# A change to a kernel

A Trainium2 kernel in raw Bass. Each change is traced through the code before it is run; then its result is given, and at the end why.

## The inputs

From the reference program:

~~~python
D_MODEL = 1024
BATCH = 1
SEQ = 1024
DEPTH = 1
N_HEADS = 8
HEAD_DIM = 64
ATT_WIDTH = N_HEADS * HEAD_DIM
PATTERNS = ((128, 1), (512, 4), (2048, 16))
SSM_GROUPS = 16
SSM_GROUP_CH = 16
SSM_WIDTH = SSM_GROUPS * SSM_GROUP_CH
SSM_STATE = 64
D_FF = 2048
CONV_W = 3
IN_WIDTH = 3 * ATT_WIDTH + SSM_WIDTH + 2 * D_MODEL
EPS = 1e-6
NEG_INF = -1e30
CHUNK = 128
A_GROUPS = 8
A_WIDTH = 512
A_HEAD = A_WIDTH // A_GROUPS
B_WIDTH = 512
CONV_WIDTH = 3
C_WIDTH = 512
POOL_WINDOWS = (2, 4, 8, 16)
C_GROUP = C_WIDTH // len(POOL_WINDOWS)
IN_TOTAL = 3 * A_WIDTH + 4 * B_WIDTH + 2 * C_WIDTH + 3 * D_MODEL
RMS_EPS = 1e-6
LN_EPS = 1e-5
_first_inputs = second_inputs
_narrow_inputs = second_inputs
_drawn_inputs = setup_inputs
def setup_inputs(seed=0):
    out = dict(first_inputs(seed))
    for name, value in second_inputs(seed + 1).items():
        if name != "x":
            out[name + "_2"] = value
    return out
def setup_inputs(seed=0):
    import zlib
    import numpy as np
    out = dict(_drawn_inputs(seed))
    spreads = {}
    factors = {'g_mix': 8.0,
     'b_gate': 8.0,
     'a_re': 64.0,
     'a_im': 46.8,
     'log_dt': 55.544,
     'b_re': 64.0,
     'b_im': 57.88,
     'c_re': 64.0,
     'c_im': 58.752,
     'b_glu': 8.0,
     'g_ffn': 5.034,
     'b_conv': 7.328}
    for name, (base, spread) in spreads.items():
        noise = np.random.default_rng([zlib.crc32(name.encode()), seed]).standard_normal(out[name].shape)
        drawn = base * np.exp(spread * noise) if base else spread * noise
        out[name] = __import__('jax').numpy.asarray(drawn.astype(out[name].dtype))
    for name, factor in factors.items():
        out[name] = (out[name] * factor).astype(out[name].dtype)
    return out
~~~

## The kernel

This version passes the check below. Parts that the changes do not touch are left out, as marked.

~~~python
from contextlib import ExitStack, contextmanager
import numpy as np
import concourse.bass as bass
from concourse import mybir
ACT = mybir.ActivationFunctionType
ALU = mybir.AluOpType
F32 = mybir.dt.float32
F32R = mybir.dt.float32r
P = 128
T = 1024
D = 1024
KD = D // P
HALF = 512
NB = 256
# ... lines 15 to 28 left out
QB = T // P
# ... lines 30 to 39 left out
NS, NPRE = NF + N_P - N_S, 7
SLOTS = (4, 5, 6, 0, 1, 2, 3)
T_ORDER = (2, 0, 1, 3)
UNITS = ([(kind, 0, p) for p in range(1, 8) for kind in ("fa", "fv")]
         + [("gate", g, j) for g in range(2) for j in range(4)]
         + [("xc", 0, 0), ("zc", 0, 0), ("gate", 2, 0), ("xc", 0, 1), ("gate", 2, 1), ("zc", 0, 1), ("gate", 2, 2)]
         + [(kind, 0, p) for p in range(2) for kind in ("u", "z")]
         + [(kind, 0, p) for p in range(2) for kind in ("xb", "cg", "bg", "zb")]
         + [("gate", 2, 3)])
KIND = [u[0] for u in UNITS]
UNIT_OF = {u: n for n, u in enumerate(UNITS)}
SG_AT, POOL_AT, WST_AT = (NF + 5, NF + 6, NF + 7, NF + 8), (NF + 10, NF + 11, NF + 14, NF + 15), NF + 1
# ... lines 52 to 58 stand in the diff
ADA_DONE = 1
S5_PE = dict(cct_done=1, drive_done=2, taps_done=4, bu_ready=5, local_done=7, y_done=8, glu_done=10)
S5_DVE = dict(lrdt_ready=1, angle_ready=2, zeros_ready=3, krylov_ready=4, ct_ready=6, read_out_ready=7, bu_read=8, x_ready=10, y_read=11, y_gated=13, y_low=15)
S5_ACT = dict(dt_ready=1, turn_ready=3, drive_ready=4, taps_ready=6, yc_ready=7, y_active=9, sig_ready=11, y_high=13)
def unit_of(i):
    return N_F + i if i < NF else N_S + i - NF
def blocks_before(n):
    return min(max(n - N_F, 0), NF) + min(max(n - N_S, 0), NS - NF)
def units_before(n):
    n -= blocks_before(n)
    return 2 * n if n <= N_PROJ else 30 + 4 * (n - N_PROJ) if n <= N_OUT else 2 * n + 8
def splits_before(n):
# ... lines 71 to 75 left out
ROWS_A = dict(b_ada=48, g_mix=8, b_gate=16, g_ffn=8, b_conv=16, c=8, a_re=8, a_im=8, d_skip=2, b_glu=2,
# ... lines 77 to 91 left out
class Steps:
    def __init__(self, eng, sem):
        self.eng, self.sem, self.base, self.n = eng, sem, 0, 0
    def __call__(self, ins):
        ins.then_inc(self.sem, 1)
        self.n += 1
        self.eng.wait_ge(self.sem, self.base + self.n)
# ... lines 99 to 121 left out
def build(nc, a, out):
    ctx = ExitStack()
    with ctx:
# ... lines 125 to 131 left out
        w_h = at("w_h", [P, 2, KD, NB], 64 * kib, F32R)
        w_l = at("w_l", [P, 2, KD, NB], 80 * kib, F32R)
# ... lines 134 to 188 left out
        diag = at("diag", [P, QB, P], 192 * kib)
# ... lines 190 to 262 left out
        NH = QB
# ... lines 264 to 284 left out
        names = """vec_in const_in late_in g_row_in dve act colt colt_read c_ready consts_ready tr
            h_ready h_out ada_done mod_ready mod_read sq_ready sq_used std_ready rstd_ready t_ready hi_ready
            u_ready w_high w_half w_split gemm us_ready gate_read s5_pe s5_dve s5_act s5_store u_in s5_load qkv_read staged s_ready sm_ready
            p_ready pt0 pt1 ptc0 ptc1 pv o_ready otr oh_ready ot_ready proj_read mix_ready mh_ready
            merged_ready out_read acc_ready silu_ready a_read v_read fh_ready f_ready down_read
            sums_ready ada_summed ada_half first_half gate_sig y_spill y_in head0 ptshort diag_ready wst_done wst_ready wst_masked v2_read vn_ready sg_done sg_read
            pooled pool_done cp_ready mc_ready m2_high m2_ready s5_in mod2_ready passed
            ln_var ln_std y_ready otr2 ostd orow
            prod_done sum_done w7_high w7_done p_copied q_done r_done c_done c11_act c11_dve g2_sig u_act z_act x_used
            op_high op_low t_sum t_high t_low hs_sq hs_used r1_done sig_used p_read x2_scaled""".split()
        s = {n: ctx.enter_context(nc.semaphore(n)) for n in names}
        def pair(name, n=2):
            return [ctx.enter_context(nc.semaphore(f"{name}{i}")) for i in range(n)]
        ada_in, w_in_, ws_in = pair("ada_in"), pair("w_in"), pair("ws_in")
        gate_out, gate_back = pair("gate_out"), pair("gate_back")
# ... lines 300 to 306 stand in the diff
        h2_back = (s["y_in"], 64), (s["y_spill"], 64), (s["vec_in"], 16 * (len(ROWS_A) + len(ROWS_B)))
        hs_in, sg_in, op_in, g2_out, sig_in = x_in[0:3], x_in[3], ada0_in[4], ada0_in[0:2], ada0_in[2:4]
        sg_out, out_a, out_b, out_c = c_in, dt_in, h_back[0], h_back[1]
        def again(count):
            return 16 + count
        def beyond(sem, count):
            return sem[0], sem[1] + count
        op_ready = (op_in, again(64)), beyond(f_in[0], 64 + 32 + 32), (op_in, again(64 + 32))
        at_a, n_a = places(ROWS_A)
        at_b, n_b = places(ROWS_B)
        assert n_a == P
        def col_a(name, j=0, n=1):
# ... lines 319 to 324 left out
        def slot(i):
            return ps[:, i, :]
# ... lines 327 to 379 left out
        def _(sp):
            sp.dma_start(ident[:], a["k_ident"]).then_inc(s["const_in"], 16)
            sp.dma_start(c_row[:], a["c"].flatten().rearrange("(r p) -> r p", p=P)).then_inc(c_in, 16)
            for t in range(0, QB, 2):
                sp.dma_start(x_tok[:, t:t + 2, :], a["x"][0].rearrange("(t p) d -> p t d", p=P)[:, t:t + 2, :])\
                  .then_inc(x_in[t // 2], 16)
            for t, rr in enumerate((ROWS_A, ROWS_B)):
                for name, r0 in places(rr)[0].items():
                    v = a[name]
                    v = v.flatten() if len(v.shape) > 1 else v
                    sp.dma_start(rows[r0:r0 + rr[name], t, :],
                                 v.rearrange("(r p) -> r p", p=P)).then_inc(s["vec_in"], 16)
            sp.dma_start(log_dt[:], a["log_dt"][0].partition_broadcast(P)).then_inc(dt_in, 16)
# ... lines 393 to 405 stand in the diff
            sp.dma_start(h_d.rearrange("c p t -> p c t"), h_t[:]).then_inc(s["h_out"], 16)
            for m, name in enumerate(("b_re", "b_im")):
                sp.dma_start(b_in[:, m], a[name][0].rearrange("(t g) n c -> (g n) t c", g=2)).then_inc(s["s5_in"], 16)
            for m, name in enumerate(("c_re", "c_im")):
                for copy in range(2):
                    sp.dma_start(cc[:, m, :, copy, :], a[name][0].rearrange("(h g) c n -> (g c) h n", h=2))\
                      .then_inc(s["s5_in"], 16)
            sp.dma_start(w_glu[:], a["w_glu"][0].rearrange("(k p) n -> p k n", p=P)).then_inc(s["s5_in"], 16)
            for sem in [s[n] for n in RAISED] + gate_out:
                sp.sem_inc(sem, AHEAD)
            def load(n, k, name, col, row=0, kc=KD):
                if N_F <= n - 2 < N_D or N_S <= n - 2 < N_P:
# ... lines 418 to 468 left out
            def head(h):
# ... lines 470 to 476 left out
            def values_of(pair):
                sp.dma_start(v_st[:, pair % 2], v_d[:, :, P * pair:P * pair + P].rearrange("t p n -> p t n"))\
                  .then_inc(v_in[pair % 2], 16)
# ... lines 480 to 495 left out
            for h in range(2):
                head(h)
# ... lines 498 to 512 left out
            for pair in range(2):
                values_of(pair)
            load_gate(1)
            load_gate(2)
            for t in range(NT):
# ... lines 518 to 524 left out
                if t in (NT // 4 + 1, NT // 2 + 1):
                    pair = t // (2 * NH) + 1
                    sp.wait_ge(s["pv"], AHEAD + 2 * NH * (pair - 1))
                    for k in range(2):
                        sp.wait_ge(qkv_out[k], 16 * (KA + 2))
                    values_of(pair)
# ... lines 531 to 537 left out
                if t % NH == 5 and h < HEADS:
                    sp.wait_ge(s["s_ready"], NH * (h - 1))
                    sp.wait_ge(s["sm_ready"], AHEAD + NH * (h - 1))
                    head(h)
# ... lines 542 to 660 left out
            def operand_out(x, c, n, rows, done, high, low):
                for hl, count in enumerate((high, low)):
# ... lines 663 to 740 left out
            sp.dma_start(g_row[:], a["final_g_2"].partition_broadcast(P)).then_inc(s["g_row_in"], 16)
# ... lines 742 to 749 left out
        def _(pool):
            nc.gpsimd.memset(ones[:], 1.0).then_inc(s["consts_ready"], 1)
            nc.gpsimd.memset(eps_rms[:], RMS_EPS).then_inc(s["consts_ready"], 1)
            nc.gpsimd.memset(eps_sq[:], RMS_EPS * RMS_EPS).then_inc(s["consts_ready"], 1)
            nc.gpsimd.memset(c_one[:], 0.0).then_inc(s["consts_ready"], 1)
            nc.gpsimd.memset(one_of[:], 0.0).then_inc(s["consts_ready"], 1)
            pool.wait_ge(s["consts_ready"], 5)
            for m in range(2):
                nc.gpsimd.memset(one_of[:, m, 2 + m:3 + m], 1.0).then_inc(s["consts_ready"], 1)
            def split(n, k, landed, before=None, kc=KD, landed_ssm=None):
# ... lines 760 to 763 left out
                if before is not None:
                    pool.wait_ge(s["gemm"], before)
                pool.sem_inc(s["passed"], 1)
                for half, done in enumerate((s["w_half"], s["w_split"])):
                    c = slice(half * kc // 2, (half + 1) * kc // 2)
                    nc.gpsimd.tensor_scalar(w_h[:, k, c, :], src[:, c, :], 1.0, None, ALU.mult).then_inc(s["w_high"], 1)
                    pool.wait_ge(s["w_high"], 2 * splits_before(n) + half + 1)
                    nc.gpsimd.tensor_tensor(w_l[:, k, c, :], src[:, c, :],
                                            w_h[:, k, c, :].bitcast(F32), ALU.subtract).then_inc(done, 1)
            def split_half(n, half, high, done):
                k, c = n % 2, slice(half * KD // 2, (half + 1) * KD // 2)
                nc.gpsimd.tensor_scalar(w_h[:, k, c, :], raw[:, k, c, :], 1.0, None, ALU.mult).then_inc(s["w_high"], 1)
                pool.wait_ge(s["w_high"], high)
                nc.gpsimd.tensor_tensor(w_l[:, k, c, :], raw[:, k, c, :],
                                        w_h[:, k, c, :].bitcast(F32), ALU.subtract).then_inc(done, 1)
# ... lines 779 to 788 left out
            def stage(h):
# ... lines 790 to 794 left out
                stage_step(nc.gpsimd.tensor_tensor(q2[other, e, :], q2[other, e, :].bitcast(F32),
                                                   k_hh[other, e, :].bitcast(F32), ALU.subtract))
                stage_step(nc.gpsimd.tensor_scalar(q2[own, e, :], q2[own, e, :].bitcast(F32), 1.0, None, ALU.mult))
                stage_step(nc.gpsimd.tensor_scalar(k_hh[:, e, :], k.bitcast(F32), 1.0, None, ALU.mult))
                stage_step(nc.gpsimd.tensor_tensor(k, k.bitcast(F32), k_hh[:, e, :].bitcast(F32), ALU.subtract))
# ... lines 800 to 817 left out
            def unit_weights(i):
# ... lines 819 to 830 left out
                nc.gpsimd.tensor_tensor(sum2[:], sum1[:], w11, ALU.subtract).then_inc(s["sum_done"], 1)
                nc.gpsimd.tensor_tensor(w21, w11, w21, ALU.subtract).then_inc(s["sum_done"], 1)
                pool.wait_ge(s["sum_done"], 4 * i + 3)
                for o, x in enumerate((sum2[:], w11, sum1[:], w22, w21, w12, w12)):
                    if o == 6:
                        pool.wait_ge(s["w7_done"], NPRE * i + 6)
                        nc.gpsimd.tensor_tensor(w12, w12, sum2[:], ALU.subtract).then_inc(s["sum_done"], 1)
                        pool.wait_ge(s["sum_done"], 4 * i + 4)
                    pool.wait_ge(s["w7_high"], NPRE * i + o + 1)
                    nc.gpsimd.tensor_tensor(w7_l[:, SLOTS[o]], x, w7_h[:, SLOTS[o]].bitcast(F32), ALU.subtract)\
# ... lines 841 to 877 left out
        def _(pe):
            def product_half(dst, k, cg, kc, high, low, th, kw=0, rest=None, each=None, base=0, after={}):
                tok = slice(HALF * th, HALF * th + HALF)
                for c in range(kc):
                    if rest is not None and c == kc // 2:
                        split_done(rest)
                    if each is not None:
                        pe.wait_ge(each, base + c + 1)
                    for p, (w, x) in enumerate(((w_h, high), (w_h, low), (w_l, high))):
                        last = nc.tensor.matmul(dst[:, tok], w[:, k, kw + c, P * cg:P * cg + P], x[:, c, tok],
                                                start=(c == 0 and p == 0), stop=(c == kc - 1 and p == 2))
                    if c in after:
                        after[c]()
                return last
            def product(dst, k, cg, kc, high, low, kw=0, rest=None, each=None):
                for th in range(2):
                    last = product_half(dst, k, cg, kc, high, low, th, kw, None if th else rest, None if th else each)
                return last
            def product_pair(slots, k, kc, high, low, ready, base=0, split=None, head=None):
                for c in range(kc):
                    if split is not None and c == 0:
                        pe.wait_ge(s["w_half"], split + 1)
                    if split is not None and c == kc // 2:
# ... lines 901 to 913 stand in the diff
                                                    start=(c == 0 and p == 0), stop=(c == kc - 1 and p == 2),
                                                    skip_group_check=True)
                        if c == kc - 1 and i % 2:
                            last.then_inc(s["gemm"], 1)
            def rows_chunk(dst, k, t0, t, c):
                tok = slice((t0 + t) * P, (t0 + t + 1) * P)
                for p, (w, x) in enumerate(((w_h, act_h), (w_h, act_l), (w_l, act_h))):
                    last = nc.tensor.matmul(dst[:, NB * t:NB * t + NB], x[:, c, tok], w[:, k, c, :],
                                            start=(c == 0 and p == 0), stop=(c == KD - 1 and p == 2),
                                            skip_group_check=True)
                return last
            def rows_half(dst, k, t0, th):
                for t in (2 * th, 2 * th + 1):
                    for c in range(KD):
                        last = rows_chunk(dst, k, t0, t, c)
# ... lines 929 to 944 left out
            def gate_part(i):
# ... lines 946 to 953 left out
                for c in range(KD // 2 * part, KD // 2 * part + KD // 2):
                    for p, (w, x) in enumerate(((w_h, act_h), (w_h, act_l), (w_l, act_h))):
# ... lines 956 to 992 left out
            def s5_local():
                pe.wait_ge(s["s5_load"], 16 * CHUNK)
                pe.wait_ge(s["s5_dve"], S5_DVE["bu_read"] + 1)
                for g in range(GROUPS):
                    last = nc.tensor.matmul(slot(1 + g % 2)[:, NCH * (g // 2):NCH * (g // 2) + NCH], toep[:, g, :], u_c[:, g, :],
                                            start=(g // 2 % 4 == 0), stop=False, skip_group_check=True)
                last.then_inc(s["s5_pe"], 1)
            def s5_out():
                pe.wait_ge(s["s5_dve"], S5_DVE["read_out_ready"])
                pe.wait_ge(s["s5_dve"], S5_DVE["x_ready"])
                for g in range(GROUPS):
                    j = g // 2
                    for m in range(2):
                        last = nc.tensor.matmul(slot(1 + g % 2)[:, NCH * j:NCH * j + NCH],
                                                read_out[group_rows(g), m, j].rearrange("p t c -> p (t c)"),
                                                s5[group_rows(g), 6 + m, NCH * j:NCH * j + NCH],
                                                start=False, stop=(m == 1), skip_group_check=True)
                    if g >= GROUPS - 2:
                        last.then_inc(s["s5_pe"], 1)
            pe.wait_ge(s["const_in"], 16)
            pe.wait_ge(c_in, 16)
            nc.tensor.transpose(slot(3)[:, 0:KD], c_row[:], ident[0:KD, 0:KD]).then_inc(s["colt"], 1)
            for t in range(QB):
# ... lines 1016 to 1018 left out
                if t >= 4:
                    pe.wait_ge(s["h_ready"], t - 3)
                for c in range(KD):
                    last = nc.tensor.transpose(slot(t % 4)[:, P * c:P * c + P], x_tok[:, t, P * c:P * c + P], ident[:])
                last.then_inc(s["tr"], 1)
            def statistics(x, adds, dst, th):
                pe.wait_ge(s["sq_used"], adds)
                for b in range(4):
                    last = nc.tensor.matmul(dst[:, b:b + 1], x[:, HALF * th + P * b:HALF * th + P * b + P], ones[:, 0:1],
                                            start=True, stop=True)
                last.then_inc(s["sums_ready"], 1)
            def everywhere(count, dst, d):
                pe.wait_ge(s["diag_ready"], count)
                return nc.tensor.matmul(dst, ones[:], d.rearrange("p b t -> p (b t)"), start=True, stop=True)
            def ada(dst, part):
                for cg in range(2):
                    last = nc.tensor.matmul(dst[:, cg:cg + 1], part[:, P * cg:P * cg + P], ones[:, 0:1], start=True, stop=True)
# ... lines 1036 to 1062 stand in the diff
            last.then_inc(s["ada_done"], 1)
            product_pair((0, 1), 0, KD, act_h, act_l, s["u_ready"], split=0, head=s["head0"])
            pe.wait_ge(s["s5_in"], 16 * 7)
            s5_columns()
            pe.wait_ge(s["us_ready"], 1)
            pe.wait_ge(s["mod_read"], 1)
            def glu():
                pe.wait_ge(s["s5_act"], S5_ACT["y_active"] + 1)
                for o in range(2):
                    for th in range(2):
                        tok = slice(HALF * th, HALF * th + HALF)
                        for c in range(2):
                            last = nc.tensor.matmul(slot(2 + o)[:, tok], w_glu[:, c, P * o:P * o + P], yg[:, c, tok],
# ... lines 1076 to 1083 left out
            def scores(t):
# ... lines 1085 to 1091 left out
                for c0 in range(0, n, HALF):
                    w = min(HALF, max(2 * P, n - c0))
                    for k in (k_hh, k_ll):
                        last = nc.tensor.matmul(slot(t % 2)[:, c0:c0 + w], q2[:, e, P * qb:P * qb + P],
                                                k[:, e, c0:c0 + w], start=(k is k_hh), stop=(k is k_ll))
# ... lines 1097 to 1114 left out
            def values(t):
                h, qb = tiles[t]
                pair = h // 2
# ... lines 1118 to 1122 left out
                if t % (2 * NH) == 0:
                    pe.wait_ge(v_in[pair % 2], 16 * (pair // 2 + 1))
# ... lines 1125 to 1128 left out
                for b in range(qb + 1):
                    last = nc.tensor.matmul(dst[:, 0:HD], src[:, P * b:P * b + P],
                                            v_st[:, pair % 2, b, HD * (h % 2):HD * (h % 2) + HD],
# ... lines 1132 to 1169 left out
            for j in range(KA):
                split_done(N_PROJ + j)
                for cg in range(2):
# ... lines 1173 to 1177 left out
                    first = s["ot_ready"] if j == 0 and cg == 0 else None
                    product(slot(2 * cg), (N_PROJ + j) % 2, cg, KA, o_h, o_l, each=first).then_inc(s["gemm"], 1)
# ... lines 1180 to 1186 left out
            for th in range(2):
                for u in range(4):
# ... lines 1189 to 1194 left out
                    if th and u == 1:
                        after[2] = lambda: everywhere(2, slot(3)[:, 0:HALF], diag_a[:, 0]).then_inc(s["rstd_ready"], 1)
                    product_half(slot(u), 1 - u // 2, u % 2, KD, act_h, act_l, th, after=after)\
                        .then_inc(s["gemm"] if th else s["first_half"], 1)
            def seventh(n, o, bank, high, low, first, ready=None):
                pe.wait_ge(s["w7_done"], NPRE * n + o + 1)
                for c in range(KD // 2):
                    if ready is not None:
                        pe.wait_ge(s["t_low"], (16 if n >= NF else 0) + 4 * c + ready)
                    for p, (w, x) in enumerate(((w7_h, high), (w7_h, low), (w7_l, high))):
                        last = nc.tensor.matmul(bank_of(n, bank), w[:, SLOTS[o], c, :], x(c),
                                                start=(first and c == 0 and p == 0), stop=(c == KD // 2 - 1 and p == 2),
                                                skip_group_check=True)
# ... lines 1208 to 1276 left out
            product_half(slot(1), 1, 1, KD, act_h, act_l, 0, after={
                4: lambda: everywhere(3, slot(3)[:, 0:HALF], diag_a[:, 1]).then_inc(s["rstd_ready"], 1)})
# ... lines 1279 to 1286 left out
            def down_half(dst, q, cg, k, th, rest=None, after={}):
                tok = slice(HALF * th, HALF * th + HALF)
                for c in range(K2):
                    if rest is not None and c == K2 // 2:
                        split_done(rest)
                    high, low = down_operand(q, c, tok)
                    for p, (w, x) in enumerate(((w_h, high), (w_h, low), (w_l, high))):
# ... lines 1294 to 1313 left out
            def spread(count, dst, d):
                everywhere(count, dst, d).then_inc(s["rstd_ready"], 1)
            for th in range(2):
                for u in range(4, KD):
# ... lines 1318 to 1328 left out
                    elif u == 5:
                        after[2] = lambda: spread(4, slot(1)[:, 0:HALF], diag_b)
# ... lines 1331 to 1335 left out
            def rows_tile(h, b, t, c):
                tok = slice((4 * h + t) * P, (4 * h + t + 1) * P)
                for p, (w, x) in enumerate(((w_h, act_h), (w_h, act_l), (w_l, act_h))):
                    last = nc.tensor.matmul(rows_of(h, b, t), x[:, c, tok], w[:, 1 - b, c, :],
                                            start=(c == 0 and p == 0), stop=(c == KD - 1 and p == 2),
                                            skip_group_check=True)
# ... lines 1342 to 1358 left out
            spread(5, slot(3)[:, HALF:T], diag_f)
# ... lines 1360 to 1384 left out
            def branch_product(m, cg):
                dst = slot(2 * (m % 2) + cg)
                for th in range(2):
                    for c in range(K2):
                        high, low = operand(m // 4, c, th)
                        for p, (w, x) in enumerate(((w_h, high), (w_h, low), (w_l, high))):
# ... lines 1391 to 1394 left out
            for m in range(12):
# ... lines 1396 to 1409 left out
                if m == 10:
                    for th in range(2):
                        last = everywhere(6, slot(1)[:, HALF * th:HALF * th + HALF], diag_e[:, 4 * th:4 * th + 4])
                    last.then_inc(s["rstd_ready"], 1)
# ... lines 1414 to 1430 left out
            def last_columns(t):
                pe.wait_ge(s["y_ready"], AHEAD + (5 if t < 2 else LAST_C + t - 1))
                for c in range(KD):
                    tok = slice(t * P, (t + 1) * P)
                    for p, (w, x) in enumerate(((w_h, act_h), (w_h, act_l), (w_l, act_h))):
# ... lines 1436 to 1455 left out
        def _(act):
# ... lines 1457 to 1460 left out
            act.wait_ge(s["consts_ready"], CONSTS)
# ... lines 1462 to 1466 left out
            act.wait_ge(s["consts_ready"], CONSTS)
# ... lines 1468 to 1485 left out
            def norm_high(before, tok, buf, shift, after={}, first=None, place=None):
                for c in range(KD):
                    act.wait_ge(s["t_ready"], before + c + 1)
                    dst, src = act_h[:, c, tok], buf(c)
                    if first is not None and c == 0:
                        dst, src = act_h[:, c, first], src[:, first]
                    if place is not None:
# ... lines 1493 to 1501 left out
            norm_high(0, slice(0, T), lambda c: nrm[:, c % 2, :], lambda c: mod[:, c:c + 1], first=slice(HALF, T))
# ... lines 1503 to 1624 left out
            def square(c, th=None):
                tok = slice(0, T) if th is None else slice(HALF * th, HALF * th + HALF)
# ... lines 1627 to 1667 left out
            def part(n, i, func, sem, dst=None):
                if i == 0:
                    act.wait_ge(s["prod_done"], NPRE * n + 6)
                    act.wait_ge(s["r_done"], n + 1)
                    A.activation(dst if dst is not None else quad(n, 0), bank_of(n, "a"), func).then_inc(s["c11_act"], 1)
# ... lines 1673 to 1675 left out
                A.activation(dst if dst is not None else quad(n, i), quad(n, i), func).then_inc(sem, 1)
# ... lines 1677 to 1768 left out
            def square2(c, th=None):
                tok = slice(0, T) if th is None else slice(HALF * th, HALF * th + HALF)
                act.wait_ge(s["down_read"], AHEAD + 24 + c + 1 + (4 if th else 0))
                A.activation(slot(c % 4)[:, tok] if c else acc[:], h_t[:, c, tok], ACT.Square).then_inc(s["sq_ready"], 1)
            def h_out2(half):
                act.wait_ge(s["down_read"], AHEAD + 24 + (12 if half else 4))
                act.dma_start(x2_d[4 * half:4 * half + 4].rearrange("c p t -> p c t"), h_t[:, 4 * half:4 * half + 4, :])\
                   .then_inc(x2_out[half], 16)
# ... lines 1777 to 1799 left out
            for b in range(KD // 2):
                sums_high(1, b)
                if b == 0:
                    act.wait_ge(x2_out[1], 16)
# ... lines 1804 to 1818 left out
            for n in range(NF, NS):
# ... lines 1820 to 1841 left out
                sem = s[{"gate": "g2_sig", "u": "u_act"}.get(kind, "z_act")]
# ... lines 1843 to 1850 left out
                elif func is not None:
                    part(n, 0, func, sem, place(0))
                    part(n, 3, func, sem, place(3))
                    part(n, 2, func, sem, place(2))
                next_high(n, 6)
                if func is not None:
                    part(n, 1, func, sem, place(1))
# ... lines 1858 to 1863 left out
            act.wait_ge(s["rstd_ready"], 6)
# ... lines 1865 to 1877 left out
        def _(dve):
            v = nc.vector
            step = Steps(dve, s["dve"])
            for t in range(QB):
                dve.wait_ge(s["tr"], t + 1)
                v.tensor_copy(h_t[:, :, P * t:P * t + P], slot(t % 4).rearrange("p (c t) -> p c t", c=KD)).then_inc(s["h_ready"], 1)
            dve.wait_ge(s["colt"], 2)
            step(v.tensor_copy(cols_a[:], slot(3)[:, 0:P]))
            v.tensor_copy(cols_b[:, 0:n_b], slot(3)[:, P:P + n_b]).then_inc(s["colt_read"], 1)
            dve.wait_ge(s["colt_read"], 1)
# ... lines 1888 to 1892 left out
                                x.unsqueeze(2).to_broadcast([P, n, P]), ALU.mult).then_inc(s["diag_ready"], 1)
            def one_over_root(count, cols=slice(0, QB)):
                dve.wait_ge(s["std_ready"], count)
                step(v.reciprocal(stat[:, 1, cols], stat[:, 0, cols]))
            def ada_sums(out, w, chunks=range(KD)):
                for c in chunks:
                    if c == 0:
                        step(v.tensor_scalar(out, w(0), c_act[:, 0:1], None, ALU.mult))
                        continue
                    ins = v.scalar_tensor_tensor(out, w(c), c_act[:, c:c + 1], out, ALU.mult, ALU.add)
                    if c < KD - 1:
                        step(ins)
# ... lines 1905 to 1911 stand in the diff
            dve.wait_ge(s["c_ready"], 1)
            ada_early(0)
            ldt, dt, lrdt, ang, abr, abi, nr, den_, rcp, fr, fi, t0, t1 = (par[:, i, :] for i in range(13))
            a_re, a_im = col_a("a_re", 0, 8), col_a("a_im", 0, 8)
            angles, turns, rest, comp = (prep[:, i, :, :] for i in range(4))
            dve.wait_ge(s["s5_act"], S5_ACT["dt_ready"] + 1)
            v.tensor_tensor(lrdt, a_re, dt, ALU.mult).then_inc(s["s5_dve"], 1)
            step(v.tensor_tensor(ang, a_im, dt, ALU.mult))
            for j in range(LOGT):
                step(v.tensor_scalar(angles[:, :, j], ang, float(2**j), None, ALU.mult))
            ada_early(1)
            step(v.tensor_scalar(turns, angles, 1 / (2 * np.pi), ROUND, ALU.mult, ALU.add))
            step(v.tensor_scalar(turns, turns, ROUND, None, ALU.subtract))
            step(v.scalar_tensor_tensor(rest, turns, -TWO_PI_PARTS[0], angles, ALU.mult, ALU.add))
            for part in TWO_PI_PARTS[1:]:
                step(v.scalar_tensor_tensor(rest, turns, -part, rest, ALU.mult, ALU.add))
# ... lines 1928 to 1934 stand in the diff
                step(v.tensor_copy(ab, step_turn[:, m, :, 0]))
            def norm(before, tok, buf, g, shift, rstd, after={}, first=None, head=None, early=None):
                def part(c, x):
                    return x[:, first] if first is not None and c == 0 else x
                def scaled(c):
                    v.scalar_tensor_tensor(part(c, buf(c)), part(c, h_t[:, c, tok]), g[:, c:c + 1], part(c, rstd),
                                           ALU.mult, ALU.mult).then_inc(s["t_ready"], 1)
                scaled(0)
                if head is not None:
                    head()
                scaled(1)
                if early is not None:
                    early()
                for c in range(KD):
                    dve.wait_ge(s["hi_ready"], before + c + 1)
                    low, src, high = (part(c, x) for x in (act_l[:, c, tok], buf(c), act_h[:, c, tok].bitcast(F32)))
                    if shift is None:
                        ins = v.tensor_tensor(low, src, high, ALU.subtract)
                    else:
                        ins = v.scalar_tensor_tensor(low, src, shift(c), high, ALU.add, ALU.subtract)
                    ins.then_inc(s["u_ready"], 1)
                    if c + 2 < KD:
                        dve.wait_ge(s["u_ready"], before + c + 1)
                        if head is not None and c == 0:
                            dve.wait_ge(s["head0"], 3)
                        scaled(c + 2)
                    if c in after:
                        after[c]()
            def ones_first(table):
                step(v.memset(table[:, 0, :, 0:1], 1.0))
                step(v.memset(table[:, 1, :, 0:1], 0.0))
            def doubled(table, n, by):
                for m in range(2):
                    f = by(m).unsqueeze(1).unsqueeze(3).to_broadcast([P, 2, STILES, n])
# ... lines 1969 to 1986 stand in the diff
                            col_a("b_ada", 0, 2 * N_ADA_EARLY).rearrange("p (g j) -> p g j", g=4), ALU.add)\
             .then_inc(s["mod_read"], 1)
            dve.wait_ge(s["mod_read"], 1)
            v.scalar_tensor_tensor(gain[:, 0], mod[:, KD:2 * KD], 1.0, col_a("g_mix", 0, KD), ALU.add, ALU.mult)\
             .then_inc(s["mod_ready"], 1)
            dve.wait_ge(s["rstd_ready"], 1)
            dve.wait_ge(s["mod_ready"], 1)
            h0 = slice(0, HALF)
            v.scalar_tensor_tensor(nrm[:, 0, h0], h_t[:, 0, h0], gain[:, 0, 0:1], slot(3)[:, h0], ALU.mult, ALU.mult)\
             .then_inc(s["head0"], 1)
            def head_low():
                dve.wait_ge(s["head0"], 2)
                v.scalar_tensor_tensor(act_l[:, 0, h0], nrm[:, 0, h0], mod[:, 0:1], act_h[:, 0, h0].bitcast(F32),
# ... lines 2000 to 2005 stand in the diff
            step(v.tensor_copy(power[:, :, :, CHUNK], step_turn[:, :, :, LOGC]))
            dve.wait_ge(s["h_out"], 16)
            dve.wait_ge(s["u_ready"], KD)
            spin = s5[:, 0:2, :].rearrange("p m (j k) -> p m j k", j=STILES)
            ones_first(spin)
            dve.wait_ge(s["s5_in"], 16 * 7)
            def per_state(x):
                return x.unsqueeze(2).to_broadcast([P, STILES, GCH])
            tb = prep2
            for m, (x, y, op) in enumerate(((0, 1, ALU.subtract), (1, 0, ALU.add))):
                step(v.tensor_tensor(bb[:, m], b_in[:, x], per_state(fr), ALU.mult))
                step(v.tensor_tensor(tb[:], b_in[:, y], per_state(fi), ALU.mult))
# ... lines 2018 to 2027 left out
            for m, (x, y, op) in enumerate(((0, 1, ALU.subtract), (1, 0, ALU.add))):
# ... lines 2029 to 2047 left out
            step(v.tensor_tensor(read_out[:, 0], read_out[:, 0], tmp, ALU.subtract))
            step(v.tensor_tensor(read_out[:, 1], steps_of(1, 1), over_steps(ct[:, 0]), ALU.mult))
            step(v.tensor_tensor(tmp, steps_of(0, 1), over_steps(ct[:, 1]), ALU.mult))
            v.scalar_tensor_tensor(read_out[:, 1], read_out[:, 1], -1.0, tmp, ALU.mult, ALU.subtract)\
# ... lines 2052 to 2061 left out
            step(v.tensor_tensor(we, we, wb, ALU.subtract))
# ... lines 2063 to 2068 left out
            for x, (p, q, op) in ((xre, (cs, sn, ALU.subtract)), (xim, (sn, cs, ALU.add))):
# ... lines 2070 to 2072 left out
                if x is xre:
# ... lines 2074 to 2104 left out
            def normalised(t):
                h, qb = tiles[t]
                dve.wait_ge(s["pv"], AHEAD + t + 1)
                step(v.reciprocal(rden[:, t % 4:t % 4 + 1], den[:, t % 4:t % 4 + 1]))
# ... lines 2109 to 2135 left out
            for o in range(2):
                dve.wait_ge(s["s5_act"], S5_ACT["y_high"] + o)
                v.tensor_tensor(ysl_st[:, o, :].rearrange("p (k t) -> p k t", t=CHUNK),
                                yg[:, o, :].rearrange("p (t k) -> p k t", t=CHUNK),
                                ysh_st[:, o, :].bitcast(F32).rearrange("p (k t) -> p k t", t=CHUNK), ALU.subtract)\
                 .then_inc(s["s5_dve"], 1)
            def o_low(c, src):
                dve.wait_ge(s["oh_ready"], c + 1)
                v.tensor_tensor(o_l[:, c, :], src, o_h[:, c, :].bitcast(F32), ALU.subtract).then_inc(s["ot_ready"], 1)
# ... lines 2145 to 2167 left out
            with step.loop(2, 4) as i:
                for b in range(2):
                    for cg in range(2):
# ... lines 2171 to 2179 left out
                        v.tensor_tensor(act_l[:, bass.ds(4 * i + c, 1), :].rearrange("p a n -> p (a n)"), mix[:, 0, :],
                                        act_h[:, bass.ds(4 * i + c, 1), :].rearrange("p a n -> p (a n)").bitcast(F32),
                                        ALU.subtract).then_inc(s["merged_ready"], 1)
                        dve.wait_ge(s["merged_ready"], 4 * i + c + 1)
            def residual(c, th=None):
                tok = slice(0, T) if th is None else slice(HALF * th, HALF * th + HALF)
# ... lines 2186 to 2192 left out
            def add_square(c, th=None):
                tok = slice(0, T) if th is None else slice(HALF * th, HALF * th + HALF)
# ... lines 2195 to 2213 left out
            dve.wait_ge(s["rstd_ready"], 2)
# ... lines 2215 to 2220 left out
            dve.wait_ge(s["rstd_ready"], 3)
# ... lines 2222 to 2224 left out
            def token_sums(phase, b):
                first, x11, x12, x21, x22 = tsum_f[1], *(tsum_f[0][:, b, i, :] for i in range(4))
                t3, t4 = first[:, b, 1, :], first[:, b, 3, :]
                if phase:
                    dve.wait_ge(x2_out[b // 2], 16)
                else:
                    dve.wait_ge(*beyond(h2_out, 32))
                sum_step(v.tensor_tensor(t3, x22, x12, ALU.subtract))
                sum_step(v.tensor_tensor(x12, x12, x11, ALU.subtract))
                sum_step(v.tensor_tensor(x22, x22, x12, ALU.subtract))
                sum_step(v.tensor_tensor(t4, x22, x21, ALU.subtract))
                for j, i in enumerate(T_ORDER):
                    dve.wait_ge(s["t_high"], 16 * phase + 4 * b + j + 1)
                    v.tensor_tensor(tsum[i // 2][:, b, 2 * (i % 2) + 1, :], tsum_f[i // 2][:, b, 2 * (i % 2) + 1, :],
                                    tsum[i // 2][:, b, 2 * (i % 2), :].bitcast(F32), ALU.subtract).then_inc(s["t_low"], 1)
# ... lines 2240 to 2250 left out
            def middle(n):
# ... lines 2252 to 2259 left out
                v.tensor_tensor(out_of(n, 2), quad(n, 2), bank_of(n, "d"), ALU.subtract).then_inc(s["c_done"], 1)
# ... lines 2261 to 2288 left out
            def f_low(p, cg):
                dve.wait_ge(s["fh_ready"], 2 * p + cg + 1)
                v.tensor_tensor(r3[:, 2 + cg, :].bitcast(F32R), r3[:, 2 + cg, :], r3[:, cg, :], ALU.subtract).then_inc(s["f_ready"], 1)
# ... lines 2292 to 2344 left out
            def add_scaled(c, th, src):
                tok = slice(0, T) if th is None else slice(HALF * th, HALF * th + HALF)
# ... lines 2347 to 2365 left out
            def root_on_diagonal(count, row, cols, d):
                dve.wait_ge(s["std_ready"], count)
                step(v.reciprocal(stat[:, row, cols], stat[:, row - 1, cols]))
# ... lines 2369 to 2385 left out
            dve.wait_ge(s["rstd_ready"], 4)
# ... lines 2387 to 2391 left out
            dve.wait_ge(s["rstd_ready"], 5)
# ... lines 2393 to 2404 left out
            def normalised_rows(tiles):
                if tiles[0] == 0:
                    dve.wait_ge(s["ln_std"], 1)
                    step(v.reciprocal(ln_rstd[:], ln_rstd[:]))
                    dve.wait_ge(s["late_in"], 16 * 13)
                for t in tiles:
                    step(v.tensor_scalar(vg[:, t, :], vg[:, t, :], bn_mv[:, t, 0:1], ln_rstd[:, t:t + 1],
                                         ALU.subtract, ALU.mult))
# ... lines 2413 to 2439 left out
            def windows(c):
                x, src = r3[:, c % 2, :], r3[:, 2 + c % 2, :]
                step(v.tensor_tensor(src[:, 0:16], src[:, 0:16], inv[:, c, :], ALU.mult))
                step(v.scalar_tensor_tensor(x[:, 16:T], src[:, 16:T], 1.0 / WINDOWS[c], x[:, 16:T], ALU.mult, ALU.subtract))
                v.tensor_tensor(x[:, 0:16], src[:, 0:16], x[:, 0:16], ALU.subtract).then_inc(s["pooled"], 1)
# ... lines 2445 to 2456 left out
            def operands_low(count, dst, high):
                dve.wait_ge(s["op_high"], count)
                v.tensor_tensor(r3[:, dst, :].bitcast(F32R), r3[:, dst, :], r3[:, high, :], ALU.subtract).then_inc(s["op_low"], 1)
# ... lines 2460 to 2470 left out
            def convolved(p, cg, first, last):
# ... lines 2472 to 2476 left out
                if first == CONV - 1:
                    step(v.tensor_scalar(taps, y, col_b("conv_w_2", 2 * K2 + c), col_a("conv_b_2", c), ALU.mult, ALU.add))
                for j in range(min(first, CONV - 2), last - 1, -1):
# ... lines 2480 to 2557 left out
            for m in range(12):
# ... lines 2559 to 2575 left out
                if x == 2:
                    for cg in range(2):
                        c = 2 * j + cg
                        dve.wait_ge(s["m2_high"], c + 1)
                        v.tensor_tensor(act_l[:, c, :], merged[:, c, :], act_h[:, c, :].bitcast(F32), ALU.subtract)\
                         .then_inc(s["m2_ready"], 1)
                if m == 7:
                    dve.wait_ge(s["std_ready"], 6)
                    step(v.reciprocal(stat_e[:, 1, :], stat_e[:, 0, :]))
                    on_diagonal(diag_e[:], stat_e[:, 1, :])
            def scaled_x2(c):
                dve.wait_ge(x2_back[c // 4], 16)
                dve.wait_ge(s["r1_done"], 1)
                v.scalar_tensor_tensor(y_t[:, c, :], y_t[:, c, :], col_b("g_final", c), rstd1[:], ALU.mult, ALU.mult)\
                 .then_inc(s["x2_scaled"], 1)
            for c in range(KD):
                scaled_x2(c)
            for c in range(LAST_C):
# ... lines 2594 to 2600 stand in the diff
                if t >= 2:
                    dve.wait_ge(row_out[t % 2], 16 * (t // 2))
                dve.wait_ge(s["otr2"], t + 1)
                step(v.tensor_copy(row[:, rest], last_of(1, t)))
                dve.wait_ge(s["gemm"], units_before(N_WO) + LAST_C + t + 1)
                v.tensor_tensor(row[:, rest], row[:, rest], last_of(0, t), ALU.add).then_inc(s["y_ready"], 1)
                dve.wait_ge(s["ostd"], t + 1)
                step(v.reciprocal(o_ssq[:, 4, t:t + 1], o_ssq[:, 3, t:t + 1]))
                v.scalar_tensor_tensor(row[:, rest], row[:, rest], o_ssq[:, 4, t:t + 1], g_row[:, rest],
                                       ALU.mult, ALU.mult).then_inc(s["orow"], 1)
                v.scalar_tensor_tensor(row[:, most], slot(2 + t % 2)[:, most], o_ssq[:, 4, t:t + 1], g_row[:, most],
                                       ALU.mult, ALU.mult).then_inc(s["orow"], 1)
# ... lines 2613 to 2624 left out
~~~

## The check

Each version is built for the chip and then run in the instruction-level simulator with its race detector on. The run must end, and the outputs must be finite and agree with the reference within bounds. A version can fail by a data race, a semaphore race, a deadlock, NaN or inf, wrong values, a read of memory that it has not written, or a refusal by the build. The simulator fills memory that was never written with NaN and refuses most reads of bytes that still belong to an earlier tile. The race detector takes semaphore waits and drains, with what follows from them, as order. Queue order serves between TensorE's matmuls and transposes, except in the row-tile case below; on another engine it does not order a compute instruction's write after an earlier compute instruction's read, whatever the distance. It also counts as data races, when nothing orders them, two engines on one PSUM bank and 32-partition quadrant, reads included; two matmuls from different row tiles of one tiling mode into one bank and quadrant; and two Pool instructions in which different Q7 cores both read or both write the same 16 partitions, the cores being counted from each operand's start partition. A wait on an engine's compute instruction covers its earlier compute instructions. Most reads of SBUF or PSUM bytes last written under another tensor's name are refused, padding included.

## Change 1, to the kernel above

~~~diff
--- before.py
+++ after.py
@@ -52,7 +52,7 @@
 USED, ROWS_FIRST, TIMES_FIRST = ("z", "zb", "cg", "bg", "zc", "fv"), ("xc", "xb", "fa"), ("cg", "bg", "fv")
 N_ADA_EARLY, N_ADA = 8, 24
 SUMMED = 1
-ADA_PARTS = ((0, 2), (2, 4), (4, 6), (6, 7), (7, 8))
+ADA_PARTS = ((0, 1), (1, 3), (3, 5), (5, 6), (6, 7), (7, 8))
 ADA_PE = 10
 CONSTS = 7
 ADA_ROWS = ((0, 4), (4, 8), (8, ADA_PE))
@@ -300,7 +300,8 @@
         qkv_out, head_in, bias_in, v_in = pair("qkv_out"), pair("head_in"), pair("bias_in"), pair("v_in")
         h_back, x2_back, row_out = pair("h_back"), pair("x2_back"), pair("row_out")
         x_in, dt_in = pair("x_in", QB // 2), ctx.enter_context(nc.semaphore("dt_in"))
-        ada0_in, x2_out = pair("ada0_in", len(ADA_PARTS)), pair("x2_out")
+        ada0_in, x2_out = pair("ada0_in", 5), pair("x2_out")
+        ada_landed = [(sem, 16) for sem in ada0_in] + [(s["g_row_in"], 16)]
         c_in = ctx.enter_context(nc.semaphore("c_in"))
         f_out, h2_out = (s["s5_in"], 16 * 7), (s["s5_store"], 16 * (3 + 2 * CHUNK))
         f_in = (s["u_in"], 16 * CHUNK), (s["s5_load"], 16 * (CHUNK + 2))
@@ -393,13 +394,13 @@
             def ada_part_in(i):
                 lo, hi = ADA_PARTS[i]
                 sp.dma_start(ada_w[:, lo:hi, :], weights("w_ada", slice(0, N_ADA_EARLY * NB), row=lo * P, k=hi - lo))\
-                  .then_inc(ada0_in[i], 16)
+                  .then_inc(ada_landed[i][0], 16)
             def first(k, col):
                 sp.dma_start(raw[:, k, :, :], weights("w_in", bass.ds(col, NB))).then_inc(w_in_[k], 16)
-            for i in range(2):
+            for i in range(4):
                 ada_part_in(i)
             first(0, 3 * ATT)
-            for i in range(2, len(ADA_PARTS)):
+            for i in range(4, len(ADA_PARTS)):
                 ada_part_in(i)
             first(1, 0)
             sp.wait_ge(s["h_ready"], QB)
@@ -901,13 +902,21 @@
                         split_done(split)
                     by_half = head is not None and c == 0
                     if by_half:
+                        first = slice(0, HALF)
+                        pe.wait_ge(head, 2)
+                        for cg in range(2):
+                            for w in (w_h, w_l):
+                                nc.tensor.matmul(slot(slots[cg])[:, first], w[:, k, 0, P * cg:P * cg + P], high[:, 0, first],
+                                                 start=w is w_h, stop=False, skip_group_check=True)
                         pe.wait_ge(head, 3)
+                        for cg in range(2):
+                            nc.tensor.matmul(slot(slots[cg])[:, first], w_h[:, k, 0, P * cg:P * cg + P], low[:, 0, first],
+                                             start=False, stop=False, skip_group_check=True)
+                        pe.wait_ge(ready, 1)
                     else:
                         pe.wait_ge(ready, base + (c + 1))
-                    for i in range(4):
-                        cg, th = (i % 2, i // 2) if by_half else (i // 2, i % 2)
-                        if by_half and i == 2:
-                            pe.wait_ge(ready, 1)
+                    for i in (1, 3) if by_half else range(4):
+                        cg, th = i // 2, i % 2
                         tok = slice(HALF * th, HALF * th + HALF)
                         for p, (w, x) in enumerate(((w_h, high), (w_h, low), (w_l, high))):
                             last = nc.tensor.matmul(slot(slots[cg])[:, tok], w[:, k, c, P * cg:P * cg + P], x[:, c, tok],
@@ -1036,27 +1045,28 @@
                 return last
             ada_dst = ps[0:4, 0, 0:HALF]
             def ada_rows(i):
-                pe.wait_ge(ada0_in[i], 16)
+                pe.wait_ge(*ada_landed[i])
                 for c in range(*ADA_PARTS[i]):
                     for g, (lo, hi) in enumerate(ADA_ROWS):
                         nc.tensor.matmul(ada_dst[:, 0:P * (hi - lo)], c_one[:, c, g, :], ada_w[:, c, P * lo:P * hi],
                                          start=(c == 0 and g == 0), stop=False, skip_group_check=True)
+            pe.wait_ge(s["consts_ready"], CONSTS)
+            pe.wait_ge(s["h_ready"], QB - 3)
+            ada_rows(0)
             pe.wait_ge(s["vec_in"], 16 * (len(ROWS_A) + len(ROWS_B)))
             pe.wait_ge(s["h_ready"], QB)
             nc.tensor.transpose(slot(3)[:, 0:P], rows[:, 0, :], ident[:])
             nc.tensor.transpose(slot(3)[:, P:P + n_b], rows[0:n_b, 1, :], ident[0:n_b, 0:n_b]).then_inc(s["colt"], 1)
-            pe.wait_ge(s["consts_ready"], CONSTS)
-            ada_rows(0)
-            pe.wait_ge(s["colt_read"], 1)
-            for th in range(2):
-                spread = everywhere(1, slot(3)[:, HALF * th:HALF * th + HALF], diag[:, 4 * th:4 * th + 4])
-            spread.then_inc(s["rstd_ready"], 1)
             for i in range(1, len(ADA_PARTS)):
                 ada_rows(i)
             pe.wait_ge(s["ada_summed"], 1)
             nc.tensor.matmul(ada_dst[:, NB:HALF], one_of[:, 0, :], ada_sum[:, 0:NB], start=False, stop=False, skip_group_check=True)
             nc.tensor.matmul(ada_dst, one_of[:, 1, :], ada_sum[:, NB:], start=False, stop=True, skip_group_check=True)\
               .then_inc(s["tr"], 1)
+            pe.wait_ge(s["colt_read"], 1)
+            for th in range(2):
+                spread = everywhere(1, slot(3)[:, HALF * th:HALF * th + HALF], diag[:, 4 * th:4 * th + 4])
+            spread.then_inc(s["rstd_ready"], 1)
             pe.wait_ge(s["c_ready"], 6)
             for j in range(4):
                 last = nc.tensor.transpose(slot(2)[:, 4 * j:4 * j + 4], ada_line[:, P * j:P * j + P], ident[0:4, 0:4])
@@ -1905,7 +1915,7 @@
                     else:
                         ins.then_inc(s["ada_summed"], 1)
             def ada_early(i):
-                dve.wait_ge(ada0_in[i], 16)
+                dve.wait_ge(*ada_landed[i])
                 ada_sums(ada_sum[:], lambda c: ada_w[:, c, ADA_PE * P:], range(*ADA_PARTS[i]))
             one_over_root(1)
             on_diagonal(diag[:], stat[:, 1, :])
@@ -1928,7 +1938,8 @@
             step(v.tensor_scalar(rest, rest, 3.1415925, -3.1415925, ALU.min, ALU.max))
             step(v.scalar_tensor_tensor(comp, rest, -1.0, rest, ALU.mult, ALU.min))
             v.tensor_scalar(comp, comp, np.pi / 2, None, ALU.add).then_inc(s["s5_dve"], 1)
-            ada_early(2)
+            for i in (2, 3):
+                ada_early(i)
             dve.wait_ge(s["s5_act"], S5_ACT["turn_ready"])
             for m, ab in enumerate((abr, abi)):
                 step(v.tensor_tensor(step_turn[:, m], turn[:, m, :, 0:LOGC + 1], mag[:], ALU.mult))
@@ -1969,18 +1980,8 @@
                     step(v.tensor_tensor(part0[:, m, :, :, 0:n], table[:, :, :, 0:n], f, ALU.mult))
                 for m, op in enumerate((ALU.subtract, ALU.add)):
                     step(v.tensor_tensor(table[:, m, :, n:2 * n], part0[:, 0, m, :, 0:n], part0[:, 1, 1 - m, :, 0:n], op))
-            for i in range(3, len(ADA_PARTS)):
+            for i in range(4, len(ADA_PARTS)):
                 ada_early(i)
-            step(v.tensor_scalar(nr, abr, 1.0, None, ALU.subtract))
-            step(v.tensor_tensor(den_, a_re, a_re, ALU.mult))
-            step(v.tensor_tensor(t0, a_im, a_im, ALU.mult))
-            step(v.tensor_tensor(den_, den_, t0, ALU.add))
-            step(v.reciprocal(rcp, den_))
-            for dst, x, y, op in ((fr, nr, abi, ALU.add), (fi, abi, nr, ALU.subtract)):
-                step(v.tensor_tensor(t0, x, a_re, ALU.mult))
-                step(v.tensor_tensor(t1, y, a_im, ALU.mult))
-                step(v.tensor_tensor(t0, t0, t1, op))
-                step(v.tensor_tensor(dst, t0, rcp, ALU.mult))
             dve.wait_ge(s["ada_done"], ADA_DONE)
             v.tensor_tensor(mod[:, 0:2 * N_ADA_EARLY].rearrange("p (g j) -> p g j", g=4),
                             slot(2)[:, 0:2 * N_ADA_EARLY].rearrange("p (j g) -> p g j", g=4),
@@ -2000,6 +2001,16 @@
                                        ALU.add, ALU.subtract).then_inc(s["head0"], 1)
             norm(0, slice(0, T), lambda c: nrm[:, c % 2, :], gain[:, 0], lambda c: mod[:, c:c + 1], slot(3),
                  first=slice(HALF, T), head=head_low)
+            step(v.tensor_scalar(nr, abr, 1.0, None, ALU.subtract))
+            step(v.tensor_tensor(den_, a_re, a_re, ALU.mult))
+            step(v.tensor_tensor(t0, a_im, a_im, ALU.mult))
+            step(v.tensor_tensor(den_, den_, t0, ALU.add))
+            step(v.reciprocal(rcp, den_))
+            for dst, x, y, op in ((fr, nr, abi, ALU.add), (fi, abi, nr, ALU.subtract)):
+                step(v.tensor_tensor(t0, x, a_re, ALU.mult))
+                step(v.tensor_tensor(t1, y, a_im, ALU.mult))
+                step(v.tensor_tensor(t0, t0, t1, op))
+                step(v.tensor_tensor(dst, t0, rcp, ALU.mult))
             ones_first(power)
             for i in range(LOGC):
                 doubled(power, 2**i, lambda m, i=i: step_turn[:, m, :, i])
@@ -2594,7 +2605,7 @@
                 dve.wait_ge(s["gemm"], units_before(N_WO) + c + 1)
                 dve.wait_ge(s["x2_scaled"], c + 1)
                 v.tensor_tensor(y_t[:, c, :], y_t[:, c, :], slot(c % 4), ALU.add).then_inc(s["y_ready"], 1)
-            dve.wait_ge(s["g_row_in"], 16)
+            dve.wait_ge(s["g_row_in"], 32)
             for t in range(QB):
                 most, rest = slice(0, LAST_C * P), slice(LAST_C * P, D)
                 row = o_row[:, t % 2, :]
~~~

### Trace

1. The hunks, in order.
 - `ADA_PARTS`: five ranges become six, `(0,1),(1,3),(3,5),(5,6),(6,7),(7,8)`.
 - Semaphores: `ada0_in` is fixed at 5, and `ada_landed` adds `(s["g_row_in"], 16)`.
 - SP: part completions go through `ada_landed`; four parts go before `first(0, ...)` and two after.
 - `product_pair`, c = 0: new half-0 matmuls, waits on `head` 2 and 3, then `ready` 1.
 - PE start: `ada_rows(0)` is hoisted to `h_ready` QB-3; the `spread` into slot 3 moves behind the final `ada_sum` matmuls.
 - DVE: waits go through `ada_landed`; parts 2 and 3 run after the angles, 4 and 5 later.
 - DVE: the `nr ... fi` block moves from before `ada_done` to after `norm`.
 - DVE end: the `g_row_in` wait goes from 16 to 32.

2. Partition of rows: 0; 1,2; 3,4; 5; 6; 7. All eight are covered once. In `ada_sums`, c = 0 occurs only in part 0 and initialises `out`. Rows 1 to 6 accumulate under `step`, and row 7 alone increments `ada_summed`. The number of `step` calls stays seven. DVE runs parts 0, 1, (2,3), (4,5), so the in-place sum is sequential.

3. Semaphore counts. `pair("ada0_in", 5)` gives indices 0 to 4, each taking one 16 from parts 0 to 4. The later aliases are `op_in = ada0_in[4]`, `g2_out = ada0_in[0:2]` and `sig_in = ada0_in[2:4]`. They count on a base of 16 through `again`, and that base is kept. Part 5 gives `g_row_in` 16.

4. Can the later `final_g_2` DMA satisfy the `g_row_in` wait of 16 in place of part 5? It is issued near SP's end, after work that depends on the ada result, so part 5 was already waited on by PE and DVE. The last DVE wait is 16 + 16 = 32, which needs both. The Trainium skill warns that two DMAs in flight on one semaphore can fill each other's counts; here only one is in flight at a time. `g_row_in` is in `names`. The old final wait of 16 with a single DMA shows that it was not raised by AHEAD.

5. `ada_rows(0)` hoisted: who last used slot 0? `ada_dst = ps[0:4, 0, 0:HALF]` is slot 0's first bank. The transposes use `slot(t % 4)`, so slot 0 holds tiles 0 and 4. DVE increments `h_ready` at each `tensor_copy`, and QB - 3 = 5 means tiles 0 to 4 have been copied out. The copies still running, tiles 5, 6 and 7, read slots 1, 2 and 3, which are other banks. No conflict arises there.

6. Operands of the hoisted call: `ada_w[:, 0]` is covered by `ada_landed[0]`, and the zero fills of `c_one` by `consts_ready` 7. Who orders the c values in `c_one`? In the old order, between the transpose loop and `ada_rows(0)`, the waits were `vec_in`, `h_ready` 8 and `consts_ready`. The first is DMA only. DVE's copy loop waits only on `tr`, so `h_ready` 6 to 8 carries nothing of `c_one` that 5 lacks. Whatever wait orders it stands in the loop's left-out lines 1016 to 1018, before both positions. Slot 3's c transpose must also be read before tile 3 overwrites it. The hoist drops no order on `c_one`.

7. Accumulation bits. The first matmul, c = 0 and g = 0, has `start=True` over columns 0 to 511. The remaining groups and parts have `start=False`, and the last `one_of` matmul has `stop=True`. Between them PE writes only slot 3 (the row transposes), another bank. A second clear does not occur in bank 0.

8. The moved `spread`. Slot 3 gets the row transposes, DVE copies `cols_a` and `cols_b`, then raises `colt_read`. PE waits `colt_read` 1 and then writes slot 3. Every reader of that result waits `rstd_ready` 1. `everywhere` waits `diag_ready` 1, raised by DVE's early `on_diagonal(diag[:])`. `ada_done` still follows the spread in PE order.

9. Does the later `rstd_ready` close a cycle? PE now first needs `ada_summed`. DVE reaches that after `dt_ready`, its own angle steps, and ACT's `turn_ready`; its `rstd_ready` 1 wait stands after `ada_done`. PE needs only `colt_read` from DVE between `tr` and `rstd_ready`, and that is early. ACT's lines around `tr` are left out; a wait of ACT on `rstd_ready` before `turn_ready` would be needed for a cycle, and none is printed.

10. Does the `tr` increment lose an order? ACT work after `tr` is no longer ordered behind the spread's reads of `diag`. The evident work is the slot 0 copy into `ada_line`, which is another bank from slot 3. The address of `ada_line` against `diag` at 192 KiB is left out; no printed line shows an overlap.

11. `product_pair`, c = 0. `w_half` 1 is waited before, and that increment sits on the `w_l` subtraction, so `w_h` and `w_l` chunks 0 to 3 are ready. `head0` is 1 from DVE's `nrm`, 2 from the high half, 3 from `head_low`, which itself waits for 2. So `head` >= 2 means `act_h[:, 0, 0:512]` is written, and >= 3 means `act_l`. The increments are chained, so neither wait is ambiguous.

12. Its arithmetic: for cg 0, `w_h` x high starts and `w_l` x high adds; the same for cg 1 in slot 1. Then `w_h` x low adds to both. Three terms per half, as before. Next `ready` 1 covers chunk 0's second half, and `i in (1, 3)` gives (cg, th) = (0,1) and (1,1), with start at p = 0 in their own banks. Chunks 1 to 7 take `range(4)`; at c = 7, i = 1 and 3 increment `gemm` twice. `stop` falls at c = 7 for all four banks. The start of one bank clears no other: the Trainium skill gives the zero region as the one 2 KiB bank of the output on the quadrants written.

13. Could PE waiting for `ready` 1 stall DVE? DVE's `norm` needs `hi_ready` from ACT and `head0` 3, nothing from PE after `rstd_ready`. That suspicion closes.

14. The `nr` block after `norm`. It reads `abr`, `abi`, `a_re`, `a_im` and writes `nr, den_, rcp, fr, fi, t0, t1`. All but the columns are rows of `par`. `norm` writes `nrm`, `act_l` and, through ACT, `act_h`. The old code kept `fr` and `fi` of the same `par` across `norm` for the later `bb` steps, so the tensor is live there. `cols_a` still serves later columns such as `g_ffn`. The first printed use of `fr` is `per_state(fr)`, after the new place. Every instruction is a `step`, so read-after-write inside the block is waited on. No wait on another engine was part of the moved block. The order of `ada_sum` before its readers comes from `ada_summed`.

15. SP reorder: `first(0, ...)` moves behind two more ada loads without a wait, so it is only later. Row counts of 1 were already used by old parts 3 and 4.

16. Weighing: no step ended in a fault. The riskiest new access is `ada_rows(0)` writing bank 0 while DVE still copies tiles, closed by `pe.wait_ge(s["h_ready"], QB - 3)`; next is the early `act_h` read, closed by `pe.wait_ge(head, 2)`. What remains is the hidden placement of `ada_line` against `diag`. The version is forecast to pass.

Verdict before the run: it passes the check (chance of passing: 84 in 100).

### Result

The version passed the check. It also gave the right result on a Trainium2 chip.

## Why change 1 passed

A near version failed with a semaphore race:

~~~text
SemaphoreRace: SP (I-206) increments semaphore 101:const_in from 16 to 32 and is not ordered after PE (I-2693)'s wait for it >= 16, which can be met by SP (I-177) (incremented it to 16) and also by this update: on hardware the wait may pass after either.
~~~

From that version to this one:

~~~diff
--- before.py
+++ after.py
@@ -302,5 +302,5 @@
         x_in, dt_in = pair("x_in", QB // 2), ctx.enter_context(nc.semaphore("dt_in"))
         ada0_in, x2_out = pair("ada0_in", 5), pair("x2_out")
-        ada_landed = [(sem, 16) for sem in ada0_in] + [(s["const_in"], 32)]
+        ada_landed = [(sem, 16) for sem in ada0_in] + [(s["g_row_in"], 16)]
         c_in = ctx.enter_context(nc.semaphore("c_in"))
         f_out, h2_out = (s["s5_in"], 16 * 7), (s["s5_store"], 16 * (3 + 2 * CHUNK))
@@ -2606,5 +2606,5 @@
                 dve.wait_ge(s["x2_scaled"], c + 1)
                 v.tensor_tensor(y_t[:, c, :], y_t[:, c, :], slot(c % 4), ALU.add).then_inc(s["y_ready"], 1)
-            dve.wait_ge(s["g_row_in"], 16)
+            dve.wait_ge(s["g_row_in"], 32)
             for t in range(QB):
                 most, rest = slice(0, LAST_C * P), slice(LAST_C * P, D)
~~~

The easiest place to break was the semaphore for the sixth `w_ada` part. `ada0_in` has five members, and in this kernel the new part takes a borrowed semaphore, which no other wait may confuse.

The near version used `(s["const_in"], 32)`. `const_in` already gets 16 from the `ident` load, and PE waits `pe.wait_ge(s["const_in"], 16)`. SP issues the second increment without waiting for PE or for the `ident` load, so the message reports that I-206's step from 16 to 32 is not ordered after PE's wait for 16, which either update can meet.

This version uses `(s["g_row_in"], 16)`. The only other printed increment of it is on the `final_g_2` load near SP's end. By then PE and DVE have passed their waits for 16, since the ada sums precede nearly everything that SP waits for before that load. The final DVE wait becomes 32, so it needs both loads; left at 16, the ada part alone would have met it.

The rule: an increment must be ordered after any earlier wait that it could also meet, or after the increments which that wait counted. The other new risk, `ada_rows(0)` writing bank 0 early, is held by `pe.wait_ge(s["h_ready"], QB - 3)`: five copies are done, and tile 4 was slot 0's last.

The trace in hindsight. The forecast was right. Steps 4 and 5 decided it: step 4 orders `final_g_2` after the waits for 16 and counts 32 at the end; step 5 finds tiles 0 to 4 copied out of slots 0 to 3 and 0. A false step: step 9 says "PE needs only `colt_read` from DVE between `tr` and `rstd_ready`"; `everywhere` also waits for `diag_ready` 1, as step 8 says, and DVE raises that before `ada_summed`, so no cycle follows from it. Steps 6, 9 and 10 rested on left-out lines: the order of `c_one`, ACT's waits around `tr`, and the address of `ada_line` against `diag`. The pass settles those three for the simulator's check; the run on the chip gave the right result too.

To carry over. When an added DMA borrows a semaphore that already has a user, check that each increment is ordered after every earlier wait it could also meet, or after the increments which that wait counted, and that the later user's wait count was raised.
